# A change to a kernel

A Trainium2 kernel in Tile. Each change is traced through the code before it is run; then its result is given, and at the end why.

## The inputs

From the reference program:

~~~python
D_MODEL = 1024
BATCH = 1
SEQ = 512
DEPTH = 1
D_MIX = D_MODEL
D_ATTN = D_MIX // 2
D_LRU = D_MIX - D_ATTN
HEAD_DIM = 64
V_DIM = 2 * HEAD_DIM
N_ATTN_HEADS = D_ATTN // V_DIM
N_LRU_BLOCKS = 8
LRU_BLOCK = D_LRU // N_LRU_BLOCKS
CONV_WIDTH = 4
CONV_PAD = (CONV_WIDTH // 2, CONV_WIDTH - 1 - CONV_WIDTH // 2)
LRU_C = 8.0
MIX_IN = 3 * D_ATTN + 2 * D_LRU
D_FF = ((8 * D_MODEL // 3 + 127) // 128) * 128
ROPE_THETA = 10000.0
Q_BLOCK = 128
EPS = 1e-6
N_SUB = 3
_first_inputs = first_inputs
_narrow_inputs = first_inputs
DEPTH_2 = 2
GRID_W = 64
CTX_LEN = 256
N_Q_HEADS = 8
N_KV_HEADS = 2
Q_PER_KV = N_Q_HEADS // N_KV_HEADS
ATTN_WIDTH = N_Q_HEADS * HEAD_DIM
KV_WIDTH = N_KV_HEADS * HEAD_DIM
POOL_WINDOWS = (2, 4, 8, 16)
POOL_GROUP = 128
POOL_WIDTH = POOL_GROUP * len(POOL_WINDOWS)
SG_GROUPS = 4
SG_GROUP_WIDTH = 128
SG_CHUNK = 128
SG_WIDTH = SG_GROUPS * SG_GROUP_WIDTH
CONV_WIDTH_2 = 512
CONV_K = 3
EVEN_IN = ATTN_WIDTH + 2 * KV_WIDTH + POOL_WIDTH
TOP_K = 2
def setup_inputs(seed=0):
    out = dict(first_inputs(seed))
    for name, value in second_inputs(seed + 1).items():
        if name != "x":
            out[name + "_2"] = value
    return out
def setup_inputs(seed=0):
    import zlib
    import numpy as np
    out = dict(_drawn_inputs(seed))
    spreads = {}
    factors = {'ctx_2': 5.707,
     'q_gain_2': 8.0,
     'k_gain_2': 8.0,
     'sg_gain_2': 4.797,
     'router_g_b_2': 23.122,
     'router_e_b_2': 24.818,
     'sg_b_2': 3.463}
    for name, (base, spread) in spreads.items():
        noise = np.random.default_rng([zlib.crc32(name.encode()), seed]).standard_normal(out[name].shape)
        drawn = base * np.exp(spread * noise) if base else spread * noise
        out[name] = __import__('jax').numpy.asarray(drawn.astype(out[name].dtype))
    for name, factor in factors.items():
        out[name] = (out[name] * factor).astype(out[name].dtype)
    return out
~~~

## The kernel

This version passes the check below. Parts that the changes do not touch are left out, as marked.

~~~python
from contextlib import ExitStack
import numpy as np
import concourse.bass as bass
import concourse.tile as tile
from concourse import mybir
F32 = mybir.dt.float32
F32R = mybir.dt.float32r
BF16 = mybir.dt.bfloat16
FP16 = mybir.dt.float16
I32 = mybir.dt.int32
AF = mybir.ActivationFunctionType
OP = mybir.AluOpType
AX = mybir.AxisListType
PSUM = bass.MemoryType.PSUM
ET = mybir.EngineType
P = 128
D = 1024
S = 512
KD = D // P
EPS = 1e-6
DFF = 2816
NF = DFF // P
FF_PARTS = (7, 6, 6, 3)
NE = 16
NX = 3
NBLK = 23
NROW = 2 * S
NOROW = 2048.0
NWROW = NE * 6 * P
LAMBDA_INIT = 0.8 - 0.6 * float(np.exp(-0.3 * 0))
VEC = {}
_o = 0
for _n, _w in (
    ("b_ada", 72), ("norm_g", 48), ("mod_b", 96), ("n1g", 16), ("n2g", 16), ("conv_w", 16), ("conv_b", 4),
    ("lru_b", 16), ("lru_lam", 8), ("subln", 1), ("q_gain", 1), ("k_gain", 1), ("pool_scale", 4),
    ("conv2_w", 12), ("rbias", 2), ("invf", 1),
):
    VEC[_n] = (_o, _w)
    _o += _w
NVEC = _o
MAT = {n: i for i, n in enumerate(("ident", "perm1", "perm2", "bd64", "ones1024", "ones128"))}
MC = {}
_o = 0
for _n, _w in (("iota", 128), ("prio", 4), ("one16", 16), ("tok", 8), ("wrow", 6)):
    MC[_n] = _o
    _o += _w
NMC = _o
def halves():
    return (slice(0, 256), slice(256, 512))
class Prog:
    def __init__(self, tc, A, ctx, nk4=27, nhf=5, nraw=3, nw=10, nmv=3):
        self.tc, self.nc, self.A = tc, tc.nc, A
        self.n = 0
        self.cp = ctx.enter_context(tc.tile_pool(name="cp", bufs=1))
        self.k4p = ctx.enter_context(tc.tile_pool(name="k4", bufs=nk4))
        self.rawp = ctx.enter_context(tc.tile_pool(name="raw", bufs=nraw))
        self.wp = ctx.enter_context(tc.tile_pool(name="w", bufs=nw))
        self.mvp = ctx.enter_context(tc.tile_pool(name="mv", bufs=nmv))
        self.hfp = ctx.enter_context(tc.tile_pool(name="hf", bufs=nhf))
        self.smp = ctx.enter_context(tc.tile_pool(name="sm", bufs=2))
        self.psp = ctx.enter_context(tc.tile_pool(name="ps", bufs=1, space=PSUM))
        self.dr = ctx.enter_context(tc.tile_pool(name="dr", bufs=1, space=bass.MemoryType.DRAM))
        self.bgq = []
        self.fixed = None
    def nm(self, s):
        self.n += 1
        return f"{s}_{self.n}"
    def k4(self, dt=F32, s="k4"):
        if self.fixed is not None:
            n = self.roles[s] = self.roles.get(s, -1) + 1
            if (s, n) not in self.fixed:
                self.fixed[s, n] = self.k4p.tile([P, 1024], dt, name=self.nm(s), tag="k4")
            return self.fixed[s, n]
        return self.k4p.tile([P, 1024], dt, name=self.nm(s), tag="k4")
    def raw(self):
        return self.rawp.tile([P, 1024], F32, name=self.nm("raw"), tag="raw")
    def w(self):
        return self.wp.tile([P, 1024], F32R, name=self.nm("w"), tag="w")
    def aux(self, dt=F32, s="aux"):
        return self.mvp.tile([P, 1024], dt, name=self.nm(s), tag="mv")
    def hf(self, dt=F32, s="hf"):
        return self.hfp.tile([P, 256], dt, name=self.nm(s), tag="hf")
    def sq(self):
        return self.hfp.tile([P, 256], F32, name=self.nm("sq"), tag="sq", bufs=3)
    def acc(self):
        return self.hfp.tile([P, 256], F32, name=self.nm("acc"), tag="acc", bufs=2)
    def pg(self, dt=F32, s="pg"):
        return self.hfp.tile([P, 512], dt, name=self.nm(s), tag="pg", bufs=5)
    def sm(self, w, dt=F32, tag=None, bufs=2, p=P):
        return self.smp.tile([p, w], dt, name=self.nm("sm"), tag=tag or f"s{w}", bufs=bufs)
    def cst(self, w, dt=F32, s="c"):
        n = self.nm(s)
        return self.cp.tile([P, w], dt, name=n, tag=n)
    def psa(self, dt=F32):
        return self.psp.tile([P, 512], dt, name=self.nm("pa"), tag="pa", bufs=3)
    def pst(self):
        return self.psp.tile([P, 512], F32, name=self.nm("pt"), tag="pt", bufs=1)
    def psb(self, dt=F32):
        return self.psp.tile([P, 1024], dt, name=self.nm("pb"), tag="pb", bufs=2)
    def vec(self, name, i=0, n=1):
        o = VEC[name][0] + i
        return self.vecs[:, o:o + n]
    def mat(self, name):
        i = MAT[name]
        return self.mats[:, i * P:(i + 1) * P]
    def soon(self, n=400):
        return self.tc.high_priority(offset=n)
    def hilo(self, src, hi, lo):
        self.nc.scalar.copy(hi, src)
        self.nc.vector.tensor_sub(lo, src, hi.bitcast(F32))
    def mm3(self, p, wh, wl, xh, xl, start, stop):
        mm = self.nc.tensor.matmul
        mm(p, wh, xh, start=start, stop=False)
        mm(p, wh, xl, start=False, stop=False)
        mm(p, wl, xh, start=False, stop=stop)
    def wload(self, src, a, w, where="ww"):
        raw = self.raw()
        hi, lo = ({"w": self.w, "k": lambda: self.k4(F32R, "wk"), "a": lambda: self.aux(F32R)}[c]() for c in where)
        n = a * w
        dst = raw[:, :n]
        if a > 1:
            dst = dst.rearrange("p (a w) -> p a w", a=a)
        self.nc.sync.dma_start(dst, src)
        self.hilo(raw[:, :n], hi[:, :n], lo[:, :n])
        return hi, lo
    def wchunk(self, arr, i, where="ww"):
        return self.wload(arr[i], 1, arr.shape[-1], where)
    def setup(self):
        nc, A = self.nc, self.A
        self.x = []
        xt = [self.k4(F32, "x") for _ in range(4)]
        srep = self.k4(F32, "srep")
        nc.sync.dma_start(srep, A["c_rep"][0])
        self.s1 = srep
        nc.scalar.activation(srep, srep, AF.Silu)
        self.vecs = self.cst(NVEC)
        nc.sync.dma_start(self.vecs, A["vecs"])
        self.mats = self.cst(len(MAT) * P)
        nc.sync.dma_start(self.mats, A["mats"])
        for i in range(4):
            nc.sync.dma_start(xt[i], A["xT"][i])
        self.set_x(xt)
        self.xs = self.dr.tile([4, P, 1024], F32, name="xs", tag="xs")
        self.eps = self.cst(1)
        nc.vector.memset(self.eps, EPS)
    def set_x(self, tiles):
        self.xt = tiles
        self.x = [t[:, j * 512:(j + 1) * 512] for t in tiles for j in range(2)]
    def spill_x(self):
        for i, t in enumerate(self.xt):
            self.nc.sync.dma_start(self.xs[i], t)
        self.xt = self.x = None
    def load_x(self):
        tiles = [self.k4(F32, "x") for _ in range(4)]
        for i, t in enumerate(tiles):
            self.nc.sync.dma_start(t, self.xs[i])
        self.set_x(tiles)
    def mv_group(self, arr, g, outs, now=False):
        def step(m):
            def go():
                if now:
                    w = self.k4(F32, "mv")
                else:
                    w = self.aux()
                self.nc.sync.dma_start(w, arr[g * 8 + m])
                for i, (s, dst) in enumerate(outs):
                    last = i == len(outs) - 1
                    junk = w if last else self.k4(F32, "junk")
                    self.nc.vector.scalar_tensor_tensor(
                        junk, w, 1.0, s, op0=OP.mult, op1=OP.mult, accum_out=dst[:, m:m + 1])
# ... lines 171 to 176 left out
    def bg(self, n):
        for _ in range(min(n, len(self.bgq))):
            self.bgq.pop(0)()
    def bg_flush(self):
        self.bg(len(self.bgq))
    def queue(self, fn):
        self.bgq.append(fn)
    def gvec(self, s="gv"):
        return self.cst(8, F32, s)
    def rstd_into(self, out, t, m, ps, n):
        nc = self.nc
        nc.scalar.activation(out, ps, AF.Abs_reciprocal_sqrt, bias=self.eps[:, 0:1], scale=1.0)
        nc.vector.tensor_scalar(m, ps, EPS, -0.5, op0=OP.add, op1=OP.mult)
        nc.vector.tensor_mul(t, out, out)
        nc.vector.tensor_mul(t, t, m)
        nc.vector.scalar_tensor_tensor(out, t, 1.5, out, op0=OP.add, op1=OP.mult)
    def rstd_half(self, acc):
        p = self.pst()
        self.nc.tensor.matmul(p[:, :256], self.mat("ones1024"), acc, start=True, stop=True)
        r, t, m = self.hf(), self.hf(), self.hf()
        self.rstd_into(r, t, m, p[:, :256], 256)
        return r
    def sq_add(self, src, acc, first):
        nc = self.nc
        if first:
            nc.scalar.square(acc, src)
        else:
            s = self.sq()
            nc.scalar.square(s, src)
            nc.gpsimd.tensor_add(acc, acc, s)
    def prenorm(self, hs, acc, G, sh, h, x=None):
        nc = self.nc
        x = x or self.x
        r = self.rstd_half(acc)
        for k in range(KD):
            t = self.hf()
            nc.vector.tensor_mul(t, x[k][:, hs], r)
            if isinstance(h[k], tuple):
                hi, lo = h[k]
                nc.scalar.activation(t, t, AF.Identity, bias=sh[:, k:k + 1], scale=G[:, k:k + 1])
                self.hilo(t, hi[:, hs], lo[:, hs])
            else:
                nc.vector.tensor_scalar(h[k][:, hs], t, G[:, k:k + 1], sh[:, k:k + 1], op0=OP.mult, op1=OP.add)
    def postnorm(self, hs, acc, y, Gp):
        nc = self.nc
        r = self.rstd_half(acc)
        acc2 = self.acc()
        for m in range(KD):
            t = self.hf()
            nc.vector.tensor_mul(t, y[m][:, hs], r)
            xm = self.x[m][:, hs]
            nc.vector.scalar_tensor_tensor(xm, t, Gp[:, m:m + 1], xm, op0=OP.mult, op1=OP.add)
            self.sq_add(xm, acc2, m == 0)
        return acc2
    def alloc_split(self, n=KD):
        out = []
        for i in range(0, n, 2):
            a, b = self.k4(F32R, "hh"), self.k4(F32R, "hl")
            for j in range(2):
                if i + j < n:
                    out.append((a[:, j * 512:(j + 1) * 512], b[:, j * 512:(j + 1) * 512]))
        return out
    def alloc_f32(self, n=KD):
        out = []
        for i in range(0, n, 2):
            a = self.k4(F32, "pg")
            out += [a[:, 0:512], a[:, 512:1024]][:n - i]
        return out
    def ffn(self, h, win, wout, boundary, split=2, bg=0):
# ... lines 246 to 248 left out
        for part, nf in enumerate(FF_PARTS):
# ... lines 250 to 252 left out
            def gate_up(pair, at, cols, n):
# ... lines 254 to 261 left out
                with self.soon():
                    sv = self.pg()[:, :n]
                    nc.scalar.activation(sv, pg[:, :n], AF.Silu)
                    nc.vector.tensor_mul(sv, sv, pu[:, :n])
                    self.hilo(sv, ah, al)
            last = part == len(FF_PARTS) - 1
            first = fs if last else fs[:split] if part == 0 else []
            pairs = []
            if last:
                self.bg_flush()
            for i, f in enumerate(first):
                pairs.append((self.wchunk(win, 2 * f), self.wchunk(win, 2 * f + 1, "kk" if i > 1 else "ww")))
            act = [self.k4(F32R, "act") for f in first]
            if last:
                dn = [self.wchunk(wout[part], i, "ka") for i in range(nf)]
                for hs in halves():
                    for pr, at in zip(pairs, act):
                        gate_up(pr, at, hs, 256)
                    acc = self.acc()
# ... lines 281 to 292 left out
                continue
            for hs in halves() if first else ():
                for pr, at in zip(pairs, act):
                    gate_up(pr, at, hs, 256)
            self.bg(bg * len(first))
            for f in fs[len(first):]:
                at = self.k4(F32R, "act")
                act.append(at)
                gate_up((self.wchunk(win, 2 * f), self.wchunk(win, 2 * f + 1)), at, slice(0, 512), 512)
                self.bg(bg)
            if y is None:
                y = self.alloc_f32()
            for m in range(KD):
# ... lines 306 to 310 left out
                if part == 0:
                    nc.scalar.copy(y[m], py)
                else:
                    nc.vector.tensor_add(y[m], y[m], py)
    def proj_steps(self, p, w, h, cols=slice(0, 512)):
        wh, wl = w
        for k in range(KD):
            ks = slice(k * P, (k + 1) * P)
            self.mm3(p, wh[:, ks], wl[:, ks], h[k][0][:, cols], h[k][1][:, cols], k == 0, k == KD - 1)
            if k % 2 == 1:
                yield 1.3
    def proj(self, *a):
        for _ in self.proj_steps(*a):
            pass
    @staticmethod
    def weave(*streams):
        live = [[0.0, t, g] for g, t in streams]
        while live:
            s = min(live, key=lambda v: v[0] / v[1])
            try:
                s[0] += next(s[2])
            except StopIteration:
                live.remove(s)
    def halfwise(self, items, h, hs):
        for w, evac in items:
            p = self.psa()[:, :256]
            self.proj(p, w, h, hs)
            with self.soon():
                evac(hs, p)
    def tok_half(self, wt, h, hs):
        pp = self.psb()
        out = []
        for b in range(2):
            bs = slice(hs.start + b * P, hs.start + (b + 1) * P)
            p = pp[:, b * 512:b * 512 + 512]
            for k in range(KD):
                wh, wl = wt[k // 2]
                ws = slice((k % 2) * 512, (k % 2) * 512 + 512)
                self.mm3(p, h[k][0][:, bs], h[k][1][:, bs], wh[:, ws], wl[:, ws], k == 0, k == KD - 1)
            out.append(p)
        return out
    def out_proj(self, srcs, arr, evac, done):
        mix = self.alloc_split()
        for k in range(KD):
            self.hilo(srcs[k], mix[k][0], mix[k][1])
        self.load_x()
        wt = [self.wchunk(arr, m, "kk" if m > 4 else "ww") for m in range(KD)]
        for hs in halves():
            acc = self.acc()
            for m in range(KD):
                py = self.psa()[:, :256]
                self.proj(py, wt[m], mix, hs)
                evac(m, hs, py, acc)
            done(hs, acc, mix)
    def rope_tables(self):
        nc = self.nc
        cs = self.k4(F32, "cs")
        pos = self.k4(I32, "pos")
        nc.sync.dma_start(pos[:, :512], self.A["pos"])
        w = self.k4(F32, "ang")
        ang, kk = w[:, :512], w[:, 512:]
# ... lines 372 to 390 left out
        return cs
    def rope(self, src, perm, cos, sin, hi, lo):
        nc = self.nc
        n = src.shape[-1]
        pp = self.psa()[:, :n]
        nc.tensor.matmul(pp, self.mat(perm), src, start=True, stop=True)
        t, u = self.pg()[:, :n], self.pg()[:, :n]
        nc.gpsimd.tensor_mul(t, src, cos)
        nc.vector.tensor_mul(u, pp, sin)
        nc.vector.tensor_add(t, t, u)
        self.hilo(t, hi, lo)
# ... lines 402 to 437 left out
    def lru_chunk(self, c, A, wg, h, arr, iy, rec):
        nc = self.nc
        if A is None:
            A = self.k4(F32, "xc")
# ... lines 442 to 449 left out
        B = self.k4(F32R, "xcs")
        xh, xl = B[:, :512], B[:, 512:]
        self.hilo(xc, xh, xl)
        T = []
# ... lines 454 to 482 left out
        py = self.psa()
# ... lines 484 to 489 left out
        nc.vector.scalar_tensor_tensor(g, g, 1.0, py, op0=OP.add, op1=OP.mult)
# ... lines 491 to 507 left out
        wt = [(self.k4(F32R, "wth"), self.k4(F32R, "wtl")) for _ in range(1)]
# ... lines 509 to 527 left out
        def flip(n, pe):
            pt = self.psa()
            for c in range(4):
                nc.tensor.transpose(pt[:, c * P:(c + 1) * P], pe[:, c * P:(c + 1) * P], self.mat("ident"))
            dst = [t.rearrange("p (c q) -> p c q", c=4)[:, :, (n % 2) * P:(n % 2 + 1) * P] for t in wt[-1]]
            self.hilo(pt.rearrange("p (c q) -> p c q", c=4), dst[0], dst[1])
        def values(half):
            for c in range(4):
                e = slice(hd * P, hd * P + P)
                el = slice(512 + e.start, 512 + e.stop)
                ks = slice(c * 256, c * 256 + 256)
                self.mm3(po[:, half * 256:half * 256 + 256], v[c][:, e], v[c][:, el], wt[-1][0][:, ks], wt[-1][1][:, ks], c == 0, c == 3)
# ... lines 540 to 561 left out
    def mixer1(self, h, cs, evac, done):
        nc, A = self.nc, self.A
        arr = A["mix_in"]
        X = [self.k4(F32, "xc") for _ in range(2)]
# ... lines 566 to 581 left out
        wg = self.wchunk(A["lru_g"], 0)
# ... lines 583 to 588 left out
            def others():
                nonlocal wg, rec
                c = i + 1
                if c < 4:
                    yield from self.diff_qk(c, arr, h, cs, qk[c])
                    if c == 2:
                        wg = self.wchunk(A["lru_g"], 1)
                        rec += self.alloc_f32(2)
                    yield from self.lru_chunk(c, X[c] if c < 2 else None, wg, h, arr, 4 + c, rec[c])
            self.weave((self.diff_head(i, *qk[i], v, att[i]), 11.0), (others(), 25.0))
        self.out_proj(att + rec, A["mix_out"], evac, done)
    def head_norm(self, ps, gain, n):
        nc = self.nc
        sq = self.pg()[:, :n]
        nc.scalar.square(sq, ps)
        pm = self.psa()[:, :n]
        nc.tensor.matmul(pm, self.mat("bd64"), sq, start=True, stop=True)
        r, t = self.pg()[:, :n], self.pg()[:, :n]
        self.rstd_into(r, t, sq, pm, n)
        nc.vector.scalar_tensor_tensor(t, ps, gain, r, op0=OP.mult, op1=OP.mult)
        return t
    def even_mixer(self, h, get_hc, evac, done):
        nc, A = self.nc, self.A
        arr = A["even_in"]
# ... lines 613 to 628 left out
        def put_v(s, n, blk):
            pt = self.psa()[:, :n]
            for b in range(n // P):
                nc.tensor.transpose(pt[:, b * P:(b + 1) * P], s[:, b * P:(b + 1) * P], self.mat("ident"))
            o = slice(blk * P, blk * P + n)
            self.hilo(pt, vh[:, o], vl[:, o])
# ... lines 635 to 649 left out
        def project_q(c):
            if c < 2:
                p = sq[c]
            else:
                p = self.psa()
                yield from self.proj_steps(p, self.wchunk(arr, 2 + c), h)
            q = self.k4(F32R, "q")
            self.rope(self.head_norm(p, self.vec("q_gain"), 512), "perm2", cos, sin, q[:, :512], q[:, 512:])
            qs.append(q)
            yield 1.7
# ... lines 660 to 665 left out
            def heads():
                yield from self.gqa_head(qs[c], slice(0, 64), kv, outs[c])
                yield from self.gqa_head(qs[c], slice(64, 128), kv, outs[c])
            def others():
                if c < 3:
                    yield from project_q(c + 1)
                yield from self.pool_chunk(c, arr, h, pw, edge, pools[c])
            self.weave((heads(), 21.0), (others(), 12.8 if c < 3 else 6.0))
        self.out_proj(outs + pools, A["even_out"], evac, done)
    def gqa_head(self, q, r, kv, out):
# ... lines 676 to 679 left out
        wt = []
        def scores(n):
# ... lines 682 to 684 left out
            for ks in (slice(0, 512), slice(512, 768)):
                self.mm3(sc[:, ks], q[r, qs], q[r, ql], kh[r, ks], kl[r, ks], True, True)
            mx, l = self.sm(1, tag="mx2", bufs=3), self.sm(1, tag="l2", bufs=3)
            nc.vector.tensor_reduce(mx, sc[:, :768], axis=AX.X, op=OP.max)
# ... lines 689 to 694 left out
        def flip(n, pe):
            th, tl, tx = wt[-1]
            pt, pc = self.psa(), self.psa()
            for b in range(6):
                dst = pt[:, b * P:(b + 1) * P] if b < 4 else pc[:, (b - 4) * P:(b - 3) * P]
                nc.tensor.transpose(dst, pe[:, b * P:(b + 1) * P], self.mat("ident"))
            js = slice((n % 2) * P, (n % 2 + 1) * P)
            self.hilo(v3(pt, 4), v3(th, 4)[:, :, js], v3(tl, 4)[:, :, js])
            tx4 = v3(tx, 4)
            self.hilo(v3(pc[:, :256], 2), tx4[:, 0:2, js], tx4[:, 2:4, js])
        def values(half):
            th, tl, tx = wt[-1]
            for b in range(6):
                vs = slice(b * P, (b + 1) * P)
                if b < 4:
                    mh, ml = th[:, b * 256:(b + 1) * 256], tl[:, b * 256:(b + 1) * 256]
                else:
                    mh, ml = tx[:, (b - 4) * 256:(b - 3) * 256], tx[:, (b - 2) * 256:(b - 1) * 256]
                self.mm3(po[:, half * 256:half * 256 + 256], vh[:, vs], vl[:, vs], mh, ml, b == 0, b == 5)
        pe = scores(0)
        yield 1.0
        for n in range(1, 5):
            ne = scores(n) if n < 4 else None
            yield 1.0
            if n % 2 == 1:
                wt.append(tuple(self.k4(F32R, "pt") for _ in range(3)))
            flip(n - 1, pe)
            yield 0.7
# ... lines 723 to 725 left out
            pe = ne
        nc.scalar.copy(out[r, :], po[r, :])
    def pool_chunk(self, g, arr, h, pw, edge, out):
        nc = self.nc
# ... lines 730 to 732 left out
        X = self.k4(F32, "px")
        T = [self.k4(F32, "py") for _ in range(min(g + 1, 2))]
        nc.gpsimd.memset(X[:, 0:8], 0.0)
        nc.gpsimd.memset(X[:, 520:528], 0.0)
        nc.scalar.copy(X[:, 8:520], p)
        src, lo, hi = X, 0, 528
        for lvl in range(g + 1):
            a, b = (1, 0) if lvl == 0 else (1 << (lvl - 1), 1 << (lvl - 1))
            lo, hi = lo + a, hi - b
            dst = T[lvl % 2]
            nc.gpsimd.tensor_add(dst[:, lo:hi], src[:, lo - a:hi - a], src[:, lo + b:hi + b])
            src = dst
        w2 = win // 2
        nc.gpsimd.tensor_mul(src[:, 8:8 + w2], src[:, 8:8 + w2], edge[:, g * 16:g * 16 + w2])
        nc.gpsimd.tensor_mul(src[:, 520 - w2:520], src[:, 520 - w2:520], edge[:, g * 16 + 16 - w2:g * 16 + 16])
        d = self.pg()
        nc.vector.scalar_tensor_tensor(d, src[:, 8:520], 1.0 / win, X[:, 8:520], op0=OP.mult, op1=OP.subtract)
        t = self.k4(F32R, "pd")
        self.hilo(d, t[:, :512], t[:, 512:])
        py = self.psa()
        ws = slice(g * P, (g + 1) * P)
        self.mm3(py, pw[0][:, ws], pw[1][:, ws], t[:, :512], t[:, 512:], True, True)
        nc.vector.tensor_scalar(out, py, self.vec("pool_scale", g), None, op0=OP.mult)
        yield 0.7
    def odd_mixer(self, h, evac, done):
        nc, A = self.nc, self.A
        arr = A["odd_in"]
        yc, yd = self.alloc_f32(4), self.alloc_f32(4)
        sgc = self.k4(F32, "sgc")
        nc.sync.dma_start(sgc, A["sg_rep"])
        sgb, sgg = sgc[:, :512], sgc[:, 512:]
        z0 = [self.pg() for _ in range(2)]
        put = lambda z: lambda hs, p: nc.scalar.copy(z[:, hs], p)
        mul = lambda z: lambda hs, p: nc.vector.tensor_mul(z[:, hs], p, z[:, hs])
        items = [(self.wchunk(arr, 3 * c + i, "ww" if c == 0 or i == 0 else "kk"), f(z0[c])) for c in range(2) for i, f in enumerate((put, mul))]
        b0 = self.pg()
# ... lines 769 to 772 left out
        for c in range(4):
            if c < 2:
                z = z0[c]
            else:
                z = self.pg()
                p = self.psa()
                self.proj(p, self.wchunk(arr, 3 * c), h)
                nc.scalar.copy(z, p)
                p = self.psa()
                self.proj(p, self.wchunk(arr, 3 * c + 1), h)
                nc.vector.tensor_mul(z, p, z)
            zc = self.pg()
            w = lambda j: self.vec("conv2_w", 4 * j + c)
            nc.vector.tensor_scalar(zc, z, w(1), None, op0=OP.mult)
            nc.vector.scalar_tensor_tensor(zc[:, 1:512], z[:, 0:511], w(0), zc[:, 1:512], op0=OP.mult, op1=OP.add)
# ... lines 788 to 796 left out
        for p in self.tok_half(wv, h, slice(0, 256)) + self.tok_half(wv, h, slice(256, 512)):
# ... lines 798 to 808 left out
            t = self.k4(F32R, "vn")
            self.hilo(v, t[:, :512], t[:, 512:])
            vn.append(t)
        sw = self.wchunk(A["sg_w"], 0)
        for g in range(4):
# ... lines 814 to 816 left out
            for n in range(4):
                self.mm3(ps[:, n * P:(n + 1) * P], vn[n][:, gs], vn[n][:, gl], sw[0][:, gs], sw[1][:, gs], True, True)
            s = self.pg()
            nc.vector.tensor_add(s.rearrange("p (n q) -> p n q", n=4), ps.rearrange("p (n q) -> p n q", n=4),
# ... lines 821 to 823 left out
            nc.vector.tensor_mul(yc[g], pu, s)
        self.out_proj(yc + yd, A["odd_out"], evac, done)
    def moe_consts(self):
        nc, A = self.nc, self.A
        t = self.k4(F32, "mc")
        nc.sync.dma_start(t[:, :NMC + 2 * P], A["moe_c"])
        self.mc = self.cst(NMC, F32, "mc")
        nc.vector.tensor_copy(self.mc, t[:, :NMC])
# ... lines 832 to 834 left out
        for l in range(2):
            t = self.cst(160, F32, "rw")
            nc.sync.dma_start(t, A["router_w"][l])
            self.rw.append(t)
        self.ytab = self.dr.tile([NROW, D], F32, name="ytab", tag="ytab")
    def mcv(self, name, n):
        o = MC[name]
        return self.mc[:, o:o + n]
    def router_half(self, l, hs, h, L):
        nc = self.nc
        p = self.psa()
        for k in range(KD):
            nc.tensor.matmul(p[:20, :256], self.rw[l][:, k * 20:(k + 1) * 20], h[k][:, hs], start=k == 0, stop=k == KD - 1)
        nc.vector.tensor_scalar(L[:, hs], p[:20, :256], self.vec("rbias", l)[:20], None, op0=OP.add)
    def table_half(self, i, h, tab):
        nc = self.nc
        for b in (2 * i, 2 * i + 1):
            bs = slice(b * P, (b + 1) * P)
            pt = self.psb()
            for k in range(KD):
                nc.tensor.transpose(pt[:, k * P:(k + 1) * P], h[k][:, bs], self.mat("ident"))
            t = self.k4(F32, "ht")
            nc.scalar.copy(t[:, :512], pt[:, :512])
            nc.vector.tensor_copy(t[:, 512:], pt[:, 512:])
            nc.sync.dma_start(tab[bs, :], t)
    def route(self, L):
        nc = self.nc
        V = nc.vector
        tt = V.tensor_tensor
        sm = lambda w, s, dt=F32: self.sm(w, dt, tag="r_" + s, bufs=1)
        pt = self.psa()
        for b in range(4):
# ... lines 867 to 870 left out
        gl = lg3[:, :, 0:4]
        r4 = lambda t: t.rearrange("p (b e) -> p b e", b=4)
        u4 = lambda t: t.unsqueeze(2)
        bc = lambda t: t.unsqueeze(2).to_broadcast((P, 4, 4))
        prio = self.mcv("prio", 4).unsqueeze(1).to_broadcast((P, 4, 4))
        def first_max(x, m, oh, tmp):
            V.tensor_reduce(u4(m), x, axis=AX.X, op=OP.max)
            tt(r4(oh), x, bc(m), OP.is_ge)
            tt(r4(oh), r4(oh), prio, OP.mult)
            V.tensor_reduce(u4(tmp), r4(oh), axis=AX.X, op=OP.max)
            tt(r4(oh), r4(oh), bc(tmp), OP.is_equal)
# ... lines 882 to 902 left out
        W = sm(8, "W" + str(self.layer))
# ... lines 904 to 909 left out
        E = sm(128, "E")
# ... lines 911 to 940 left out
        for dst, src in ((E8, self.mcv("iota", 16)), (X8, xb)):
            tt(t3, e3, src.unsqueeze(1).to_broadcast((P, 8, 16)), OP.mult)
            V.tensor_reduce(dst.unsqueeze(2), t3, axis=AX.X, op=OP.add)
        q, m8, blk, pm = sm(8, "q"), sm(8, "m8"), sm(8, "blk"), sm(8, "pm")
        V.tensor_scalar(m8, P8, 128.0, None, op0=OP.is_ge)
        V.scalar_tensor_tensor(q, P8, 256.0, m8, op0=OP.is_ge, op1=OP.add)
        V.scalar_tensor_tensor(q, P8, 384.0, q, op0=OP.is_ge, op1=OP.add)
        V.scalar_tensor_tensor(pm, q, -128.0, P8, op0=OP.mult, op1=OP.add)
        tt(blk, X8, q, OP.add)
        tt(blk, blk, E8, OP.subtract)
        tt(blk, blk, m8, OP.mult)
        tt(blk, blk, E8, OP.add)
        pi = self.psa()
        for j in range(8):
            a = self.smp.tile([P, P], FP16, name=self.nm("oa"), tag="oa", bufs=3)
            bm = self.smp.tile([P, 24], FP16, name=self.nm("ob"), tag="ob", bufs=3)
            V.tensor_scalar(a, self.mcv("iota", P), pm[:, j:j + 1], None, op0=OP.is_equal)
            V.tensor_scalar(bm, self.mcv("iota", 24), blk[:, j:j + 1], self.mcv("tok", 8)[:, j:j + 1],
                            op0=OP.is_equal, op1=OP.mult)
            nc.tensor.matmul(pi[:, :24], a, bm, start=j == 0, stop=j == 7)
        rows, low = sm(24, "rows"), sm(24, "low")
        V.tensor_scalar(rows, pi[:, :24], NOROW, None, op0=OP.add)
        oidx = sm(24, "oidx" + str(self.layer), I32)
        V.tensor_copy(oidx, rows)
        V.tensor_scalar(low, rows, float(S), float(-S), op0=OP.is_ge, op1=OP.mult)
        idx = sm(24, "idx" + str(self.layer), I32)
        tt(idx, rows, low, OP.add)
        x7 = sm(7 * 16, "x7")
        x73 = x7.rearrange("p (j e) -> p j e", j=7)
        tt(x73, inc.unsqueeze(1).to_broadcast((P, 7, 16)), self.mcv("iota", 7).unsqueeze(2).to_broadcast((P, 7, 16)), OP.is_le)
        eid = sm(8, "eid")
        V.tensor_reduce(eid[:, 0:7].unsqueeze(2), x73, axis=AX.X, op=OP.add)
        wr = sm(42, "wr" + str(self.layer), I32)
        for j in range(7):
            V.scalar_tensor_tensor(wr[:, 6 * j:6 * j + 6], eid[:, j:j + 1].to_broadcast((P, 6)), float(6 * P),
                                   self.mcv("wrow", 6), op0=OP.mult, op1=OP.add)
        nx = sm(1, "nx" + str(self.layer), I32)
        V.tensor_copy(nx, inc[:, 15:16])
        return W, oidx, idx, wr, nx
    def gather(self, out, table, idx, last):
        self.nc.gpsimd.indirect_dma_start(out=out, out_offset=None, in_=table, in_offset=bass.IndirectOffsetOnAxis(ap=idx, axis=0),
                                          bounds_check=last, oob_is_err=False)
    def moe_weights(self, l, e, tiles):
        wg = self.A[f"moe_w{l}"]
        out = []
        for i in tiles:
            raw = self.raw()
            hi, lo = (self.w(), self.w()) if i % 3 == 0 else (self.k4(F32R, "mwh"), self.k4(F32R, "mwl"))
            if isinstance(e, int):
                self.nc.sync.dma_start(raw, wg[(e * 6 + i) * P:(e * 6 + i + 1) * P, :])
            else:
                self.gather(raw, wg, e[:, i:i + 1], NWROW - 1)
            self.hilo(raw, hi, lo)
            out.append((hi, lo))
        return out
    def block_x(self, st):
        nc = self.nc
        xg = self.aux()
        self.gather(xg, st["tab"], st["idx"][:, st["blk"]:st["blk"] + 1], S - 1)
        pt = self.psb()
        for k in range(KD):
            ks = slice(k * P, (k + 1) * P)
            nc.tensor.transpose(pt[:, ks], xg[:, ks], self.mat("ident"))
        st["x"] = xh, xl = self.k4(F32R, "xh"), self.k4(F32R, "xl")
        self.hilo(pt, xh, xl)
    def block_in(self, st):
        nc = self.nc
        xh, xl = st["x"]
        wt = self.moe_weights(st["l"], st["e"], range(4))
        pg = self.psa()
        for k in range(KD):
            ks = slice(k * P, (k + 1) * P)
            wh, wl = wt[k // 2]
            ws = slice((k % 2) * 512, (k % 2) * 512 + 512)
            self.mm3(pg, xh[:, ks], xl[:, ks], wh[:, ws], wl[:, ws], k == 0, k == KD - 1)
        st["s"] = s = self.hf()
        nc.scalar.activation(s, pg[:, :256], AF.Silu)
        nc.vector.tensor_mul(s, s, pg[:, 256:512])
    def block_out(self, st):
        nc = self.nc
        s, blk = st["s"], st["blk"]
        wt = self.moe_weights(st["l"], st["e"], (4, 5))
        pa = self.psa()
        for c in range(2):
            cs = slice(c * P, (c + 1) * P)
            nc.tensor.transpose(pa[:, cs], s[:, cs], self.mat("ident"))
        ah, al = self.hf(F32R, "ah"), self.hf(F32R, "al")
        self.hilo(pa[:, :256], ah, al)
        py = self.psb()
        for n in range(2):
            ns = slice(n * 512, n * 512 + 512)
            for c in range(2):
                cs = slice(c * P, (c + 1) * P)
                wh, wl = wt[c]
                self.mm3(py[:, ns], ah[:, cs], al[:, cs], wh[:, ns], wl[:, ns], c == 0, c == 1)
        y = self.k4(F32, "ye")
        nc.scalar.copy(y[:, :512], py[:, :512])
        nc.vector.tensor_copy(y[:, 512:], py[:, 512:])
        nc.gpsimd.indirect_dma_start(out=self.ytab, out_offset=bass.IndirectOffsetOnAxis(ap=st["oidx"][:, blk:blk + 1], axis=0),
                                     in_=y, in_offset=None, bounds_check=NROW - 1, oob_is_err=False)
    def blocks(self, sts):
        for i in range(len(sts) + 2):
            if i < len(sts):
                self.block_x(sts[i])
            if 0 <= i - 1 < len(sts):
                self.block_in(sts[i - 1])
            if 0 <= i - 2:
                self.block_out(sts[i - 2])
    def moe(self, l, routed, tab, g2, done):
        nc = self.nc
        W, oidx, idx, wr, nx = routed
        ytab = self.ytab
        block = lambda j, e: {"l": l, "blk": j, "e": e, "idx": idx, "oidx": oidx, "tab": tab}
        dyn = lambda j: wr[:, 6 * j:6 * j + 6]
        nx = nc.values_load(nx[0:1, 0:1], min_val=0, max_val=7)
        self.blocks([block(e, e) for e in range(NE)] + [block(NE + j, dyn(j)) for j in range(NX)])
        self.tc.no_sync_barrier()
        with self.tc.If(nx > NX):
            self.fixed = {}
            for j in range(NX, 7):
                self.roles = {}
                self.blocks([block(NE + j, dyn(j))])
            self.fixed = None
        self.tc.no_sync_barrier()
        for i, hs in enumerate(halves()):
            acc = self.acc()
            for b in (2 * i, 2 * i + 1):
                bs = slice(b * P, (b + 1) * P)
                ys = []
                for c in range(2):
                    t = self.k4(F32, "yc")
                    j = c * 4 + b
                    nc.sync.dma_start(t, ytab[j * P:(j + 1) * P, :])
                    ys.append(t)
                nc.vector.tensor_scalar(ys[0], ys[0], W[:, b:b + 1], None, op0=OP.mult)
                nc.vector.scalar_tensor_tensor(ys[0], ys[1], W[:, 4 + b:5 + b], ys[0], op0=OP.mult, op1=OP.add)
                pt = self.psb()
                for k in range(KD):
                    ks = slice(k * P, (k + 1) * P)
                    nc.tensor.transpose(pt[:, ks], ys[0][:, ks], self.mat("ident"))
                for k in range(KD):
                    xk = self.x[k][:, bs]
                    nc.vector.scalar_tensor_tensor(xk, pt[:, k * P:(k + 1) * P], g2[:, k:k + 1], xk, op0=OP.mult, op1=OP.add)
            if done is not None:
                for k in range(KD):
                    self.sq_add(self.x[k][:, hs], acc, k == 0)
                done(hs, acc)
def program(tc, A, stop=None):
    nc = tc.nc
    with ExitStack() as ctx:
        K = Prog(tc, A, ctx)
        K.setup()
        def finish():
            for k in range(KD):
                nc.sync.dma_start(A["out"][k], K.x[k])
        ada = [K.gvec("ada") for _ in range(9)]
        for g in (1, 0):
            K.mv_group(A["w_ada"], g, [(K.s1, ada[g])], now=True)
        sh1, G1, Gp1 = ([K.gvec("ad") for _ in range(3)] for _ in range(3))
        def pre_vecs(j):
            nc.vector.tensor_add(sh1[j], ada[3 * j], K.vec("b_ada", 24 * j, 8))
            nc.vector.tensor_add(G1[j], ada[3 * j + 1], K.vec("b_ada", 24 * j + 8, 8))
            nc.vector.scalar_tensor_tensor(G1[j], G1[j], 1.0, K.vec("norm_g", 16 * j, 8), op0=OP.add, op1=OP.mult)
        def post_vecs(j, w):
            nc.vector.tensor_add(Gp1[j], ada[3 * j + 2], K.vec("b_ada", 24 * j + 16, 8))
            nc.vector.scalar_tensor_tensor(Gp1[j], Gp1[j], w, K.vec("norm_g", 16 * j + 8, 8), op0=OP.mult, op1=OP.mult)
        pre_vecs(0)
        K.mv_group(A["w_ada"], 2, [(K.s1, ada[2])])
        K.queue(lambda: post_vecs(0, 0.5))
        for j in (1, 2):
            for g in (1, 0):
                K.mv_group(A["w_ada"], 3 * j + g, [(K.s1, ada[3 * j + g])])
            K.queue(lambda j=j: pre_vecs(j))
            K.mv_group(A["w_ada"], 3 * j + 2, [(K.s1, ada[3 * j + 2])])
            K.queue(lambda j=j: post_vecs(j, 1.0 if j == 1 else 0.5))
        def first_h(src, hv, hs_list, G, sh):
            for hs in hs_list:
                acc = K.acc()
                for k in range(KD):
                    K.sq_add(src[k][:, hs], acc, k == 0)
                K.prenorm(hs, acc, G, sh, hv, src)
        h = K.alloc_split()
        first_h(K.x, h, halves(), G1[0], sh1[0])
        class To:
            def __init__(self, G, sh, h=None, split=True, extra=None):
                self.h, self.G, self.sh, self.split, self.extra = h, G, sh, split, extra
            def __call__(self, hs, acc):
                if self.h is None:
                    self.h = K.alloc_split() if self.split else K.alloc_f32()
                K.prenorm(hs, acc, self.G, self.sh, self.h)
                if self.extra:
                    self.extra(hs, self.h)
        def post_boundary(j, nxt):
            def go(hs, acc, y):
                acc2 = K.postnorm(hs, acc, y, Gp1[j])
                if nxt is not None:
                    nxt(hs, acc2)
            return go
        ffw = lambda n: (A[n + "_in"], [A[f"{n}_out{i}"] for i in range(len(FF_PARTS))])
        to = To(G1[1], sh1[1], h)
        cs = [None]
        def pre_mixer1():
            cs[0] = K.rope_tables()
            K.softplus4()
            K.diff_lambda()
# ... lines 1146 to 1150 left out
        y1 = K.alloc_f32
        st = {}
        def evac1(m, hs, py, acc):
            if "y" not in st:
                st["y"] = K.alloc_f32()
            nc.scalar.copy(st["y"][m][:, hs], py)
            K.sq_add(py, acc, m == 0)
        to2 = To(G1[2], sh1[2])
        pb = post_boundary(1, to2 if stop != "mix1" else None)
        def done1(hs, acc, mix):
            to2.h = mix
            pb(hs, acc, st["y"])
        K.mixer1(to.h, cs[0], evac1, done1)
        if stop == "mix1":
            return finish()
        s2, s3 = K.k4(F32, "s2"), K.k4(F32, "s3")
        for t, i in ((s2, 1), (s3, 2)):
            nc.sync.dma_start(t, A["c_rep"][i])
            nc.scalar.activation(t, t, AF.Silu)
        mod = [[K.gvec("mod") for _ in range(6)] for _ in range(2)]
# ... lines 1171 to 1173 left out
        def mod_vecs(l, i):
            for g in range(3 * i, 3 * i + 3):
                nc.vector.tensor_add(mod[l][g], mod[l][g], K.vec("mod_b", 48 * l + 8 * g, 8))
            gn = K.vec(("n1g", "n2g")[i], 8 * l, 8)
            nc.vector.scalar_tensor_tensor(G2[l][i], mod[l][3 * i + 1], 1.0, gn, op0=OP.add, op1=OP.mult)
        def ctx_vecs():
            for g in range(2):
                nc.vector.tensor_add(cmod[g], cmod[g], K.vec("mod_b", 8 * g, 8))
            nc.vector.scalar_tensor_tensor(Gc, cmod[1], 1.0, K.vec("n1g", 0, 8), op0=OP.add, op1=OP.mult)
        for l in range(2):
            for g in range(6):
# ... lines 1185 to 1190 left out
                if g % 3 == 2:
                    K.queue(lambda l=l, i=g // 3: mod_vecs(l, i))
        if stop == "ffn2":
            K.bgq = []
            to3 = None
        else:
            to3 = To(G2[0][0], mod[0][0], to2.h)
        K.queue(K.moe_consts)
        K.ffn(to2.h, *ffw("ffn2"), post_boundary(2, to3), bg=5)
        K.bg_flush()
        if stop == "ffn2":
            return finish()
        h = to3.h
        for l in range(2):
            K.layer = l
            g1, g2 = mod[l][2], mod[l][5]
            def evac2(m, hs, py, acc):
                xm = K.x[m][:, hs]
                nc.vector.scalar_tensor_tensor(xm, py, g1[:, m:m + 1], xm, op0=OP.mult, op1=OP.add)
                K.sq_add(xm, acc, m == 0)
            tab = K.dr.tile([S, D], F32, name=f"tab{l}", tag=f"tab{l}")
            L = K.hfp.tile([20, S], F32, name=f"L{l}", tag="pg", bufs=5)
            def routing(hs, hv):
                K.router_half(l, hs, hv, L)
                K.table_half(hs.start // 256, hv, tab)
            to_moe = To(G2[l][1], mod[l][3], split=False, extra=routing)
            if l == 0:
                def get_hc():
                    ct = [K.k4(F32, "ctx") for _ in range(2)]
                    xc, hc = [], []
                    cp = [(K.k4(F32R, "hch"), K.k4(F32R, "hcl")) for _ in range(2)]
                    for i in range(2):
                        nc.sync.dma_start(ct[i], A["ctxT"][i])
                        for j in range(4):
                            js = slice(j * 256, (j + 1) * 256)
                            xc.append(ct[i][:, js])
                            hc.append((cp[i][0][:, js], cp[i][1][:, js]))
                    first_h(xc, hc, (slice(0, 256),), Gc, cmod[0])
                    return hc
                K.even_mixer(h, get_hc, evac2, (lambda hs, acc, mix: to_moe(hs, acc)) if stop != "mixL0" else (lambda hs, acc, mix: None))
            else:
                K.odd_mixer(h, evac2, (lambda hs, acc, mix: to_moe(hs, acc)) if stop != "mixL1" else (lambda hs, acc, mix: None))
            if stop == f"mixL{l}":
                return finish()
            routed = K.route(L)
            to_next = To(G2[1][0], mod[1][0]) if l == 0 and stop != "moe0" else None
            K.moe(l, routed, tab, g2, to_next)
            if stop == f"moe{l}":
                return finish()
            if l == 0:
                h = to_next.h
        finish()
def _fm(w):
    k, n = w.shape
    return np.ascontiguousarray(w.reshape(k // P, P, n // P, P).transpose(2, 1, 0, 3).reshape(n // P, P, k))
def _tok(w):
    return w.reshape(4, 2, P, 512).transpose(0, 2, 1, 3).reshape(4, P, 1024)
def _cols(v):
    return np.asarray(v).reshape(-1, P).T
def _ffn_layout(w_in, w_out, pre, out):
    g = _fm(w_in[:, :DFF])
    u = _fm(w_in[:, DFF:])
    out[pre + "_in"] = np.stack([g, u], 1).reshape(2 * NF, P, D)
    f0 = 0
    for i, n in enumerate(FF_PARTS):
        o = _fm(w_out[f0 * P:(f0 + n) * P])
        if i == len(FF_PARTS) - 1:
            o = o.transpose(1, 0, 2).reshape(P, n, 1024).transpose(1, 0, 2)
        out[f"{pre}_out{i}"] = o
        f0 += n
def constants():
    m = {n: np.zeros((P, P), np.float32) for n in MAT}
    i = np.arange(P)
    m["ident"][i, i] = 1.0
    for p in range(P):
        d = p % 64
        if d < 32:
            m["perm1"][p + 32, p] = -1.0
        else:
            m["perm1"][p - 32, p] = 1.0
        d = p % 32
        if d < 16:
            m["perm2"][p + 16, p] = -1.0
        else:
            m["perm2"][p - 16, p] = 1.0
    m["bd64"][:64, :64] = 1.0 / 64
    m["bd64"][64:, 64:] = 1.0 / 64
    m["ones1024"][:] = 1.0 / 1024
    m["ones128"][:] = 1.0 / 128
# ... lines 1280 to 1304 left out
def layout(i):
# ... lines 1306 to 1312 left out
    def put(name, a):
        o, w = VEC[name]
        v[:, o:o + w] = a
# ... lines 1316 to 1325 left out
    put("q_gain", np.tile(i["q_gain_2"].reshape(64, 1), (2, 1)))
    put("k_gain", np.tile(i["k_gain_2"].reshape(64, 1), (2, 1)))
# ... lines 1328 to 1369 left out
    out["router_w"] = rw.reshape(2, KD, P, 20).transpose(0, 2, 1, 3).reshape(2, P, 160)
    gu = np.concatenate([i["w_gate_2"], i["w_up_2"]], 3).reshape(2, NE, 4, 2, P, 512).transpose(0, 1, 2, 4, 3, 5)
    dn = i["w_down_2"].reshape(2, NE, 2, P, D)
    mw = np.concatenate([gu.reshape(2, NE, 4, P, 1024), dn], 2).reshape(2, NWROW, 1024)
    out["moe_w0"], out["moe_w1"] = mw
    return {k: np.ascontiguousarray(a) for k, a in out.items()}
OUT_SHAPE = (KD, P, S)
def kernel(**inputs):
    import concourse.bacc as bacc
    from concourse.bass_utils import run_bass_kernel_spmd as run
    arrays = layout(inputs)
    nc = bacc.Bacc("TRN2", target_bir_lowering=False, num_devices=1)
    A, ins = {}, {}
    for name, a in arrays.items():
        ins["in_" + name] = a
        A[name] = nc.dram_tensor("in_" + name, a.shape, mybir.dt.from_np(a.dtype), kind="ExternalInput").ap()
    A["out"] = nc.dram_tensor("out", OUT_SHAPE, F32, kind="ExternalOutput").ap()
    with tile.TileContext(nc) as tc:
        program(tc, A)
    r = run(nc, [ins], core_ids=[0])
# ... lines 1390 to 1392 left out
~~~

## The check

Each version is built for the chip and then run in the instruction-level simulator with its race detector on. The run must end, and the outputs must be finite and agree with the reference within bounds. A version can fail by a data race, a semaphore race, a deadlock, NaN or inf, wrong values, a read of memory that it has not written, or a refusal by the build. The simulator fills memory that was never written with NaN and refuses most reads of bytes that still belong to an earlier tile. Tile gives a tile its slot at its first write; tiles of one tag take their slots in the order in which the code first writes them, while other ready work may be reordered; a deadlock over slots is found when the kernel is built. The race detector takes semaphore waits and drains, with what follows from them, as order. Queue order serves between TensorE's matmuls and transposes, except in the row-tile case below; on another engine it does not order a compute instruction's write after an earlier compute instruction's read, whatever the distance. It also counts as data races, when nothing orders them, two engines on one PSUM bank and 32-partition quadrant, reads included; two matmuls from different row tiles of one tiling mode into one bank and quadrant; and two Pool instructions in which different Q7 cores both read or both write the same 16 partitions, the cores being counted from each operand's start partition. A wait on an engine's compute instruction covers its earlier compute instructions. Most reads of SBUF or PSUM bytes last written under another tensor's name are refused, padding included.

## Change 1, to the kernel above

~~~diff
--- before.py
+++ after.py
@@ -48,7 +48,7 @@
 def halves():
     return (slice(0, 256), slice(256, 512))
 class Prog:
-    def __init__(self, tc, A, ctx, nk4=27, nhf=5, nraw=3, nw=10, nmv=3):
+    def __init__(self, tc, A, ctx, nk4=27, nhf=5, nraw=5, nw=8, nmv=3):
         self.tc, self.nc, self.A = tc, tc.nc, A
         self.n = 0
         self.cp = ctx.enter_context(tc.tile_pool(name="cp", bufs=1))
~~~

### Trace

1. The diff has one hunk, the defaults of `Prog.__init__`. `nraw` goes from 3 to 5 (pool `raw`, tag `raw`, F32 [128,1024]), and `nw` goes from 10 to 8 (pool `w`, tag `w`, F32R [128,1024]). `program` calls `Prog(tc, A, ctx)`, so the defaults apply. No PSUM tag, semaphore call, shape or index changes.

2. Space. A `raw` slot takes 1024 × 4 = 4096 bytes per partition, and so does a `w` slot. Before: 3 × 4096 + 10 × 4096 = 53248. After: 5 × 4096 + 8 × 4096 = 53248. The sum is equal, so the pools fit exactly as before.

3. Do more `raw` slots lose an order? `wload` writes `raw` by `dma_start`, and `hilo` reads it with `scalar.copy` and `vector.tensor_sub`. Each tile has its own name, and reuse waits on the release, which Tile generates. Five slots only let DMAs start earlier. Nothing here can race or block.

4. Which places hold many `w` tiles at once? Each `wchunk(..., "ww")` takes two: hi and lo. The old limit was five pairs; the new one is four.

5. MoE: `moe_weights` uses `self.w()` only if `i % 3 == 0`. Tiles 0 and 3 of `range(4)` give two pairs, 4 slots, and (4, 5) give none. This fits 8. The `odd_mixer` items take "ww" for (c=0,i=0), (c=0,i=1) and (c=1,i=0), three pairs, 6 slots; what the left-out lines there add is unknown.

6. `ffn`, last part: `nf` = 3 and `first = fs`. The line `pairs.append((self.wchunk(win, 2 * f), self.wchunk(win, 2 * f + 1, "kk" if i > 1 else "ww")))` takes 4 w tiles at i=0, 4 at i=1 and 2 at i=2, 10 in all. Then `for hs in halves(): for pr, at in zip(pairs, act): gate_up(...)` uses every pair in both halves. Tiles 9 and 10 need the slots of i=0's gate pair, which is last read in half 1. Half 0 needs tiles 9 and 10 for i=2. Whether half 1's i=0 matmuls could go ahead depends on the PSUM allocations of `gate_up`, which are left out. The demand of 10 against 8 stands, but this place is not closed by printed lines alone.

7. `out_proj` is printed in full: `wt = [self.wchunk(arr, m, "kk" if m > 4 else "ww") for m in range(KD)]`. Values m = 0..4 take "ww": m=0 slots 0,1; m=1 slots 2,3; m=2 slots 4,5; m=3 slots 6,7. For m=4 no slot is left. Under the old 10 it took slots 8,9, an exact fit.

8. When does m=0's pair come free? `for hs in halves(): ... for m in range(KD): py = self.psa()[:, :256]; self.proj(py, wt[m], mix, hs)`. Its last reader is half 1, m=0, at columns 256:512. The release depends on all accessors, so half 0's read at columns 0:256 does not free it.

9. Could the scheduler pull half 1, m=0 ahead of half 0, m=4? Its first matmul is the first write of a `pa` tile. Number the `pa` tiles of this loop: half 0 gives 0..7, half 1, m=0 gives 8. Tiles of one tag are first written in code order, so tile 8 is written after tile 4. Tile 4 is written by `proj` with `wt[4]`, which reads the fifth pair. That pair's first write is `scalar.copy(hi, src)` in `hilo`, waiting for m=0's slot. The slot waits for the matmuls into tile 8. The loop is closed: w tile 9 → release of wt[0] → `pa` tile 8 → `pa` tile 4 → w tile 9.

10. Could another release break the loop? Tiles of `wt[1]`, `wt[2]` and `wt[3]` are also read in half 1, into `pa` tiles 9, 10 and 11, all later than tile 4. Pairs from before `out_proj` are already counted out, since all 8 slots are taken by m = 0..3. The two extra `raw` slots serve only the staging and cannot stand in for a `w` tile.

11. Is it reached always? `mixer1` ends in `self.out_proj(att + rec, A["mix_out"], evac, done)`, with no runtime condition. The even and odd mixers repeat it.

12. Weighing: space, races and operand legality are untouched. The slot cycle in `out_proj` is certain on every schedule, and the last part of `ffn` has the same demand of ten and is met earlier in the code. A cycle over slots is found at the build, before any value could be computed. The forecast is a deadlock reported by the build.

Verdict before the run: it deadlocks (chance of passing: 2 in 100).

### Result

The version deadlocked.

~~~text
DeadlockException: Deadlock detected!
Tile w_450_2624 (needed by I-2627, InstTensorCopy from kernel.py::109) is waiting for a slot of tag 'w' of pool 'w' (bufs=8); all of that tag's slots are held by w_438_2600, w_439_2601, w_441_2606, w_442_2607, w_444_2612, w_445_2613, w_447_2618, w_448_2619.
Tile raw_591_3444 (needed by I-3447, InstDMACopy from kernel.py::123) is waiting for a slot of tag 'raw' of pool 'raw' (bufs=5); all of that tag's slots are held by raw_449_2623, raw_579_3420, raw_582_3426, raw_585_3432, raw_588_3438.
Tile pa_479_2859 (needed by I-2860, InstMatmult from kernel.py::113) is waiting for a slot of tag 'pa' of pool 'ps' (bufs=3); all of that tag's slots are held by pa_474_2819, pa_475_2831, pa_477_2845.
If the tiles on a line above must be live at the same time, raise bufs= for their tag or give some of them another tag.
  line 1387, in kernel: with tile.TileContext(nc) as tc:
~~~

## Trying a fix

Steps 6 and 7 found this fault. Tag 'w' has bufs=8, and `w_450_2624` is the ninth tile. Its eight holders, `w_438_2600` to `w_448_2619`, fit the four pairs of i=0 and i=1 in step 6, likely the place met first. Step 7's fifth pair needs the same cure.

~~~diff
--- before.py
+++ after.py
@@ -73,6 +73,6 @@
             return self.fixed[s, n]
         return self.k4p.tile([P, 1024], dt, name=self.nm(s), tag="k4")
-    def raw(self):
-        return self.rawp.tile([P, 1024], F32, name=self.nm("raw"), tag="raw")
+    def raw(self, dt=F32):
+        return self.rawp.tile([P, 1024], dt, name=self.nm("raw"), tag="raw")
     def w(self):
         return self.wp.tile([P, 1024], F32R, name=self.nm("w"), tag="w")
@@ -116,5 +116,5 @@
     def wload(self, src, a, w, where="ww"):
         raw = self.raw()
-        hi, lo = ({"w": self.w, "k": lambda: self.k4(F32R, "wk"), "a": lambda: self.aux(F32R)}[c]() for c in where)
+        hi, lo = ({"w": self.w, "r": lambda: self.raw(F32R), "k": lambda: self.k4(F32R, "wk"), "a": lambda: self.aux(F32R)}[c]() for c in where)
         n = a * w
         dst = raw[:, :n]
@@ -271,5 +271,5 @@
                 self.bg_flush()
             for i, f in enumerate(first):
-                pairs.append((self.wchunk(win, 2 * f), self.wchunk(win, 2 * f + 1, "kk" if i > 1 else "ww")))
+                pairs.append((self.wchunk(win, 2 * f, "rr" if i > 1 else "ww"), self.wchunk(win, 2 * f + 1, "kk" if i > 1 else "ww")))
             act = [self.k4(F32R, "act") for f in first]
             if last:
@@ -355,5 +355,5 @@
             self.hilo(srcs[k], mix[k][0], mix[k][1])
         self.load_x()
-        wt = [self.wchunk(arr, m, "kk" if m > 4 else "ww") for m in range(KD)]
+        wt = [self.wchunk(arr, m, "kk" if m > 4 else "rr" if m == 4 else "ww") for m in range(KD)]
         for hs in halves():
             acc = self.acc()
~~~

Both places now hold eight `w` tiles and two `raw` tiles, which leaves three `raw` slots for staging, as many as before the change. Space and the `k4` count stay equal, and both tags have 4096-byte slots. The new risk is the shared order of staging and weights in `raw`, which closes no visible cycle. The left-out lines of the mixers may hold a fifth `w` pair across halves; that is the main doubt. Chance of passing: 66 in 100.

The patched version passed the check.

The pass confirms that ten `w` tiles against eight slots was the fault. It was not run on a chip. The patch cures the fault and keeps `nraw=5` and `nw=8`, but gives up part of the change: while the fifth pair lives, three `raw` slots stage loads, as before. The mixers' left-out lines, the forecast's main doubt, brought no deadlock. That the message stems from `ffn` rests partly on left-out lines. Neither place was tested alone.

## Why change 1 failed

The rule that decides is stated under the check: a tile gets its slot at its first write, and tiles of one tag are first written in code order. A pair that both trips of `for hs in halves()` read is not free before the second trip, so all such pairs need slots at once where the second trip's reads cannot go ahead of the first trip's. Before the change, `nw=10` gave the five pairs of each place exactly the slots that they need.

On a chip. The build stops while the instructions are being ordered, so no program exists and nothing reaches a chip.

The trace in hindsight. The forecast was right. Its deciding steps 7 to 9 closed the cycle in `out_proj`, while the message likely comes from the last part of `ffn`, which step 6 had counted correctly and left open because `gate_up` is unprinted; step 12 ranked it as earlier in the code. The cause, `nw=8` under ten live tiles, is the same in both places.

The message itself speaks against `out_proj`: the last numbers of the waiting and held `pa` tiles lie 12 and 14 apart, while `proj` puts 24 matmuls between two `pa` tiles there. If it stems from `ffn`, it also settles step 6's doubt: the second half's matmuls could not go ahead. The `out_proj` cycle was never reported by itself. Step 5 left the unprinted lines of `odd_mixer` open; the patched version passes with eight `w` slots, so they do not deadlock there.

To carry over. When a change lowers `bufs` for a tag, count the tiles of that tag that must be live at the same time, such as those that both halves of a loop read where the second half's reads cannot go ahead of the first half's, starting with the earliest user in the code. Slots gained by another tag in the same trade do not help, unless some of the tiles are moved to that tag.
